# A change to a kernel

A Trainium2 kernel in Tile. Each change is traced through the code before it is run; then its result is given, and at the end why.

## The inputs

From the reference program:

~~~python
D_MODEL = 1024
BATCH = 1
SEQ = 1024
DEPTH = 1
D_MIX = D_MODEL
D_CONV = D_MIX // 2
CONV_GROUPS = 8
D_GLA = D_MIX - D_CONV
GLA_HEADS = 4
HEAD_V = D_GLA // GLA_HEADS
HEAD_K = HEAD_V // 2
D_GLA_K = GLA_HEADS * HEAD_K
GATE_RANK = 16
GATE_NORMALIZER = 16.0
CHUNK = 64
D_FF = 2816
CONV_WIDTH = 3
EPS = 1e-6
SPLIT_SIZES = (D_CONV, D_CONV, D_CONV,
               D_GLA_K, D_GLA_K, D_GLA, D_GLA,
               GATE_RANK, GATE_RANK)
D_IN = sum(SPLIT_SIZES)
kernel_name = "hybrid_shortconv_gla_convffn_encoder"
_drawn_inputs = setup_inputs
def setup_inputs(seed: int = 0) -> dict:
    key = jax.random.key(seed)
    ks = jax.random.split(key, 20)
    f32 = jnp.float32
    nrm = lambda k, shape, scale: jax.random.normal(k, shape, f32) * scale
    gain = lambda k, shape: 1.0 + 0.05 * jax.random.normal(k, shape, f32)
    return {
        "x": jax.random.normal(ks[0], (BATCH, SEQ, D_MODEL), f32),
        "norm_mix_pre": gain(ks[1], (DEPTH, D_MODEL)),
        "norm_mix_post": gain(ks[2], (DEPTH, D_MODEL)),
        "norm_ffn_pre": gain(ks[3], (DEPTH, D_MODEL)),
        "norm_ffn_post": gain(ks[4], (DEPTH, D_MODEL)),
        "w_in": nrm(ks[5], (DEPTH, D_MODEL, D_IN), D_MODEL ** -0.5),
        "conv_a": nrm(ks[6], (DEPTH, CONV_WIDTH, D_CONV), CONV_WIDTH ** -0.5),
        "gate_up_fwd": nrm(ks[7], (DEPTH, GATE_RANK, D_GLA_K), GATE_RANK ** -0.5),
        "gate_bias_fwd": nrm(ks[8], (DEPTH, D_GLA_K), 0.1),
        "gate_up_bwd": nrm(ks[9], (DEPTH, GATE_RANK, D_GLA_K), GATE_RANK ** -0.5),
        "gate_bias_bwd": nrm(ks[10], (DEPTH, D_GLA_K), 0.1),
        "gla_head_norm": gain(ks[11], (DEPTH, HEAD_V)),
        "w_out": nrm(ks[12], (DEPTH, D_MIX, D_MODEL), D_MIX ** -0.5),
        "w_up": nrm(ks[13], (DEPTH, D_MODEL, 2 * D_FF), D_MODEL ** -0.5),
        "conv_ffn": nrm(ks[14], (DEPTH, CONV_WIDTH, 2 * D_FF), CONV_WIDTH ** -0.5),
        "w_down": nrm(ks[15], (DEPTH, D_FF, D_MODEL), D_FF ** -0.5),
    }
def setup_inputs(seed=0):
    import zlib
    import numpy as np
    out = dict(_drawn_inputs(seed))
    spreads = {}
    factors = {'gate_bias_fwd': 4.621, 'gate_bias_bwd': 4.306}
    for name, (base, spread) in spreads.items():
        noise = np.random.default_rng([zlib.crc32(name.encode()), seed]).standard_normal(out[name].shape)
        drawn = base * np.exp(spread * noise) if base else spread * noise
        out[name] = jnp.asarray(drawn.astype(out[name].dtype))
    for name, factor in factors.items():
        out[name] = (out[name] * factor).astype(out[name].dtype)
    return out
~~~

## The kernel

This version passes the check below.

~~~python
from contextlib import ExitStack
import concourse.bass as bass
import concourse.tile as tile
from concourse import mybir
from concourse.masks import make_identity
from concourse._compat import with_exitstack
F32 = mybir.dt.float32
F32R = mybir.dt.float32r
I32 = mybir.dt.int32
AF = mybir.ActivationFunctionType
ALU = mybir.AluOpType
PSUM = bass.MemoryType.PSUM
DRAM = bass.MemoryType.DRAM
P = 128
D = 1024
L = 1024
KT = D // P
NT = L // P
HALF = 512
HEADS = 4
DK = 64
DV = 128
CH = 64
NC = L // CH
RANK = 16
FF = 2816
NFC = FF // P
EPS = 1e-6
O_GB, O_GC, O_GV, O_Q, O_K, O_V, O_GO, O_LR = 0, 512, 1024, 1536, 1792, 2048, 2560, 3072
VR = 544
VH = VR // 2
NQ = NFC // 2
@with_exitstack
def kernel_body(
    ctx: ExitStack,
    tc: tile.TileContext,
    x: bass.AP,
    norm_mix_pre: bass.AP,
    norm_mix_post: bass.AP,
    norm_ffn_pre: bass.AP,
    norm_ffn_post: bass.AP,
    w_in: bass.AP,
    conv_a: bass.AP,
    gate_up_fwd: bass.AP,
    gate_bias_fwd: bass.AP,
    gate_up_bwd: bass.AP,
    gate_bias_bwd: bass.AP,
    gla_head_norm: bass.AP,
    w_out: bass.AP,
    w_up: bass.AP,
    conv_ffn: bass.AP,
    w_down: bass.AP,
    out: bass.AP,
):
    nc = tc.nc
    x = x[0]
    out = out[0]
    w_in = w_in[0].rearrange("(k p) n -> p k n", p=P)
    w_out = w_out[0]
    w_up = w_up[0].rearrange("(k p) n -> p k n", p=P)
    w_down = w_down[0]
    cpool = ctx.enter_context(tc.tile_pool(name="cpool", bufs=1))
    actp = ctx.enter_context(tc.tile_pool(name="actp", bufs=4))
    ypool = ctx.enter_context(tc.tile_pool(name="ypool", bufs=8))
    wpool = ctx.enter_context(tc.tile_pool(name="wpool", bufs=6))
    rawp = ctx.enter_context(tc.tile_pool(name="rawp", bufs=3))
    psp = ctx.enter_context(tc.tile_pool(name="psp", bufs=4, space=PSUM))
    dramp = ctx.enter_context(tc.tile_pool(name="dramp", bufs=8, space=DRAM))
    def ps_tile(name):
        return psp.tile([P, 1024], F32, tag="ps", name=name)
    def act_tile(name):
        return actp.tile([P, KT, HALF], F32R, tag="act", name=name)
    ident = cpool.tile([P, P], F32, tag="ident", name="ident")
    make_identity(nc, ident)
    eps = cpool.tile([P, 1], F32, tag="eps", name="eps")
    nc.vector.memset(eps, EPS)
    small = ctx.enter_context(tc.tile_pool(name="small", bufs=4))
    pinned = [False]
    def keep(ins):
        return tc.keep_in_program_order(ins) if pinned[0] else ins
    def rstd_of(ss, width, rest=None):
        n = ss.shape[1]
        v = small.tile([P, n], F32, tag=f"rv{n}", name="rv")
        a = small.tile([P, n], F32, tag=f"rs{n}", name="rs")
        t = small.tile([P, n], F32, tag=f"rt{n}", name="rt")
        bias = eps[:, 0:1] if rest is None else rest
        keep(nc.scalar.activation(a, ss, AF.Ln, bias=bias, scale=1.0 / width))
        keep(nc.vector.tensor_scalar(v, ss, 1.0 / width, bias, op0=ALU.mult, op1=ALU.add))
        keep(nc.scalar.activation(a, a, AF.Exp, scale=-0.5))
        if n == 1:
            keep(nc.vector.scalar_tensor_tensor(t, a, v[:, 0:1], a, op0=ALU.mult, op1=ALU.mult))
        else:
            nc.vector.tensor_mul(t, a, a)
            nc.vector.tensor_mul(t, t, v)
        keep(nc.vector.tensor_scalar(t, t, -0.5, 1.5, op0=ALU.mult, op1=ALU.add))
        keep(nc.vector.tensor_mul(a, a, t))
        return a
    def gain_tile(pool, g, name, bufs):
        t = pool.tile([P, D], F32, tag=name, name=name, bufs=bufs)
        nc.sync.dma_start(out=t, in_=g[0:1, :].broadcast_to([P, D]))
        return t
    def split_weight(raw, shape, name, pool=None, tag="w"):
        pool = pool or wpool
        hi = pool.tile(shape, F32R, tag=tag, name=name + "h")
        lo = pool.tile(shape, F32R, tag=tag, name=name + "l")
        nc.scalar.copy(hi, raw)
        nc.vector.tensor_sub(lo, raw, hi.bitcast(F32))
        return hi, lo
    def load_cols(pieces, name):
        n = sum(w for _, _, w in pieces)
        raw = rawp.tile([P, KT, n], F32, tag="raw", name=name + "r")
        o = 0
        for src, c0, w in pieces:
            nc.sync.dma_start(out=raw[:, :, o : o + w], in_=src[:, :, c0 : c0 + w])
            o += w
        return split_weight(raw, [P, KT, n], name)
    def act_table(name):
        tc.keep_in_program_order(nc.scalar.preload_act_table_set(name))
    def feature_chunk_halves(w, act, name, apart=False):
        wh, wl = w
        ps = ps_tile(name)
        for hf in range(2):
            if apart and hf:
                ps = ps_tile(name + "b")
            o = ps[:, hf * HALF : (hf + 1) * HALF]
            xh, xl = act[hf]
            for k in range(KT):
                keep(nc.tensor.matmul(o, wh[:, k, :], xh[:, k, :], start=(k == 0), stop=False))
                keep(nc.tensor.matmul(o, wh[:, k, :], xl[:, k, :], start=False, stop=False))
                keep(nc.tensor.matmul(o, wl[:, k, :], xh[:, k, :], start=False, stop=(k == KT - 1)))
                if k == KT // 2 - 1:
                    yield
            yield ps
    between = []
    def feature_chunk(w, act, name):
        wh, wl = w
        ps = ps_tile(name)
        o = [ps[:, hf * HALF : (hf + 1) * HALF] for hf in range(2)]
        for k in range(KT):
            for a, wt in ((0, wh), (1, wh), (0, wl)):
                for hf in range(2):
                    nc.tensor.matmul(o[hf], wt[:, k, :], act[hf][a][:, k, :], start=(k == 0 and wt is wh and a == 0),
                                     stop=(k == KT - 1 and wt is wl))
            if between:
                between.pop(0)()
        return ps
    def transpose_steps(h, act, t, name, parts=1):
        hi, lo = act[t // 4]
        sl = slice((t % 4) * P, (t % 4 + 1) * P)
        pieces = []
        for i in range(parts):
            ks = slice(i * KT // parts, (i + 1) * KT // parts)
            ps = ps_tile(f"{name}_{i}")[:, 0 : D // parts].rearrange("p (k t) -> p k t", t=P)
            for k in range(ks.start, ks.stop):
                keep(nc.tensor.transpose(ps[:, k - ks.start, :], h[:, k * P : (k + 1) * P], ident))
            pieces.append((ks, ps))
        yield
        for ks, ps in pieces:
            keep(nc.scalar.copy(hi[:, ks, sl], ps))
        yield
        for ks, ps in pieces:
            keep(nc.vector.tensor_sub(lo[:, ks, sl], ps, hi[:, ks, sl].bitcast(F32)))
    def transpose_split(h, act, t, name, parts=1):
        for _ in transpose_steps(h, act, t, name, parts):
            pass
    hT = [(act_tile(f"hTh{i}"), act_tile(f"hTl{i}")) for i in range(2)]
    mix = ExitStack()
    gp = mix.enter_context(tc.tile_pool(name="gp", bufs=1))
    V = [gp.tile([P, HEADS * DV], F32, tag=f"V{t}", name=f"V{t}") for t in range(NT)]
    lrT = gp.tile([96, L], F32R, tag="lrT", name="lrT")
    NPB = 21
    prm = cpool.tile([P, P + NPB], F32, tag="prm", name="prm")
    act_table("natural_log_exp_and_others")
    with ExitStack() as n1:
        np_ = n1.enter_context(tc.tile_pool(name="np", bufs=2))
        xts = [np_.tile([P, D], F32, tag="x", name=f"x{t}", bufs=4) for t in range(NT)]
        lr96 = np_.tile([P, NT, 96], F32R, tag="lr96", name="lr96", bufs=1)
        def load_x(t):
            nc.sync.dma_start(out=xts[t], in_=x[t * P : (t + 1) * P, :])
        def load_vr(i):
            pool = rawp if i < 3 else np_
            raw = pool.tile([P, 2, VR], F32, tag="raw", name=f"vr{i}r", bufs=3 if i < 3 else 1)
            nc.sync.dma_start(out=raw[:, :, 0:512], in_=w_in[:, 2 * i : 2 * i + 2, O_V : O_V + 512])
            nc.sync.dma_start(out=raw[:, :, 512:VR], in_=w_in[:, 2 * i : 2 * i + 2, O_LR : O_LR + 32])
            return raw
        load_x(0)
        g1 = gain_tile(np_, norm_mix_pre, "g1", 1)
        vraw = [load_vr(0), load_vr(1)]
        load_x(1)
        vraw += [load_vr(2), load_vr(3)]
        load_x(2)
        load_x(3)
        hs = [None] * NT
        def vr_tiles(i):
            pool = wpool if i < 3 else np_
            return [pool.tile([P, 2, VR], F32R, tag="w", name=f"vr{i}{c}") for c in "hl"]
        vrw = [vr_tiles(i) for i in range(4)]
        def split_hi(i):
            keep(nc.scalar.copy(vrw[i][0], vraw[i]))
        def split_lo(i):
            keep(nc.vector.tensor_sub(vrw[i][1], vraw[i], vrw[i][0].bitcast(F32)))
        def norm_stats(t):
            hs[t] = h = np_.tile([P, D], F32, tag="h", name=f"h{t}")
            ss = small.tile([P, 1], F32, tag="ss", name=f"ss{t}")
            keep(nc.scalar.activation(h, xts[t], AF.Square, accum_out=ss))
            return rstd_of(ss, D)
        def norm_scale(t, rs, parts=1):
            for i in range(parts):
                r = slice(i * D // parts, (i + 1) * D // parts)
                keep(nc.vector.scalar_tensor_tensor(hs[t][:, r], xts[t][:, r], rs[:, 0:1], g1[:, r],
                                                    op0=ALU.mult, op1=ALU.mult))
        def proj_v(t, order):
            ps = ps_tile(f"pv{t}")
            th, tl = hT[t // 4]
            sl = slice((t % 4) * P, (t % 4 + 1) * P)
            for j, (k, i) in enumerate(order):
                wh, wl = vrw[k // 2]
                a, w = ((th, wh), (tl, wh), (th, wl))[i]
                for n in range(2):
                    keep(nc.tensor.matmul(ps[:, n * 512 : n * 512 + VH], a[:, k, sl],
                                          w[:, k % 2, n * VH : (n + 1) * VH],
                                          start=(j == 0), stop=(j == 3 * KT - 1)))
                yield
            nc.scalar.copy(V[t][:, 0:VH], ps[:, 0:VH])
            nc.scalar.copy(V[t][:, VH:512], ps[:, 512 : 512 + 512 - VH])
            lr = ps[:, 512 + 512 - VH : 512 + VH]
            z = lr96[:, t, :]
            nc.vector.tensor_copy(z[:, 0:32], lr)
            nc.vector.tensor_sub(z[:, 32:64], lr, z[:, 0:32].bitcast(F32))
            nc.vector.tensor_copy(z[:, 64:96], z[:, 0:32].bitcast(F32))
        def take(it, n):
            for _ in range(n):
                next(it, None)
        pinned[0] = True
        rs = norm_stats(0)
        norm_scale(0, rs, 2)
        split_hi(0)
        split_lo(0)
        transpose_split(hs[0], hT, 0, "tx0", 2)
        split_hi(1)
        split_lo(1)
        norm_scale(1, norm_stats(1))
        split_hi(2)
        order = [(0, 0), (1, 0), (0, 2), (1, 2), (2, 0), (3, 0), (0, 1), (1, 1), (2, 1), (3, 1), (2, 2), (3, 2)]
        order += [(k, i) for ks in ((4, 5), (6, 7)) for i in (0, 1) for k in ks] + [(k, 2) for k in range(4, KT)]
        pv = proj_v(0, order)
        take(pv, 16)
        ht = transpose_steps(hs[1], hT, 1, "tx1")
        take(ht, 1)
        split_hi(3)
        split_lo(2)
        take(ht, 1)
        split_lo(3)
        take(ht, 1)
        norm_scale(2, norm_stats(2))
        take(pv, 9)
        order = [(k, i) for i in (0, 2, 1) for k in range(KT)]
        for t in range(1, NT):
            pv = proj_v(t, order)
            if t == 1:
                take(pv, 12)
            if t + 2 < NT:
                norm_scale(t + 2, norm_stats(t + 2))
            if t + 1 < NT:
                transpose_split(hs[t + 1], hT, t + 1, f"tx{t + 1}")
            if t + 3 < NT:
                load_x(t + 3)
            take(pv, 25)
            if t == 2:
                pinned[0] = False
        stk = np_.tile([P, 2, P], F32, tag="stk", name="stk", bufs=1)
        cf = conv_ffn[0].rearrange("t (r p) -> (t r) p", p=P)
        nc.sync.dma_start(out=stk[:, 0, :], in_=cf[0:P, :])
        nc.sync.dma_start(out=stk[0:4, 1, :], in_=cf[P : P + 4, :])
        nc.sync.dma_start(out=stk[4:16, 1, :], in_=conv_a[0].rearrange("t (r p) -> (t r) p", p=P))
        nc.sync.dma_start(out=stk[16:17, 1, :], in_=gla_head_norm[0:1, :])
        nc.sync.dma_start(out=stk[17:21, 1, 0:DK], in_=gate_bias_fwd[0].rearrange("(h p) -> h p", p=DK))
        nc.sync.dma_start(out=stk[17:21, 1, DK:P], in_=gate_bias_bwd[0].rearrange("(h p) -> h p", p=DK))
        pp = ps_tile("pprm")
        nc.tensor.transpose(pp[:, 0:P], stk[:, 0, :], ident)
        nc.tensor.transpose(pp[:, P : P + NPB], stk[0:NPB, 1, :], ident[0:NPB, 0:NPB])
        nc.vector.tensor_copy(prm, pp[:, 0 : P + NPB])
        pt = ps_tile("plr")
        for t in range(NT):
            nc.tensor.transpose(pt[0:96, t * P : (t + 1) * P], lr96[:, t, :].bitcast(F32), ident)
        nc.vector.tensor_copy(lrT, pt[0:96, :])
    def ffn_tap(t, r):
        return prm[:, t * 44 + r : t * 44 + r + 1]
    def conv_tap(t, r):
        return prm[:, 132 + t * 4 + r : 132 + t * 4 + r + 1]
    g_head = prm[:, 144:145]
    def gate_bias(h):
        return prm[:, 145 + h : 146 + h]
    up_raw = gp.tile([32, HEADS, P], F32, tag="upraw", name="upraw")
    up96 = gp.tile([96, HEADS, P], F32R, tag="up96", name="up96")
    nc.gpsimd.memset(up_raw, 0.0)
    nc.sync.dma_start(out=up_raw[0:RANK, :, 0:DK], in_=gate_up_fwd[0].rearrange("r (h d) -> r h d", d=DK))
    nc.sync.dma_start(out=up_raw[RANK : 2 * RANK, :, DK:P], in_=gate_up_bwd[0].rearrange("r (h d) -> r h d", d=DK))
    nc.vector.tensor_copy(up96[0:32], up_raw)
    nc.vector.tensor_copy(up96[32:64], up_raw)
    nc.vector.tensor_sub(up96[64:96], up_raw, up96[0:32].bitcast(F32))
    mask = gp.tile([P, 2, CH], I32, tag="mask", name="mask")
    rst = gp.tile([P, NC, CH], F32, tag="rst", name="rst")
    rstv = rst.rearrange("p c i -> p (c i)")
    Am = gp.tile([P, 2, HALF], F32, tag="Am", name="Am")
    mtmp = Am.rearrange("p a i -> p (a i)")[:, 0 : 2 * CH].rearrange("p (a i) -> p a i", a=2)
    nc.gpsimd.memset(mtmp, 1.0)
    for hf in range(2):
        r = slice(hf * CH, (hf + 1) * CH)
        nc.gpsimd.affine_select(out=mtmp[r, 0, :], in_=mtmp[r, 0, :], pattern=[[1, CH]], base=0,
                                channel_multiplier=-1, compare_op=ALU.is_ge, fill=0.0)
        nc.gpsimd.affine_select(out=mtmp[r, 1, :], in_=mtmp[r, 1, :], pattern=[[-1, CH]], base=0,
                                channel_multiplier=1, compare_op=ALU.is_ge, fill=0.0)
    nc.vector.tensor_copy(mask, mtmp)
    nc.gpsimd.memset(rst, 1.0)
    nc.gpsimd.memset(rst[0:DK, :, 0:1], 0.0)
    nc.gpsimd.memset(rst[DK:P, :, CH - 1 : CH], 0.0)
    nc.gpsimd.memset(Am, 0.0)
    mp = mix.enter_context(tc.tile_pool(name="mp", bufs=1))
    def unit(tag, name, dt=F32, bufs=1):
        return mp.tile([P, L], dt, tag=tag, name=name, bufs=bufs)
    yT = [None] * KT
    def gla_head(h):
        w = load_cols([(w_in, O_Q + h * DK, DK), (w_in, O_K + h * DK, DK)], f"qk{h}")
        ps = feature_chunk(w, hT, f"pqk{h}")
        qd = unit("qd", f"qd{h}", bufs=2)
        kd = unit("kd", f"kd{h}")
        nc.scalar.activation(qd[0:DK], ps[0:DK], AF.Copy, scale=DK ** -0.5)
        nc.scalar.activation(qd[DK:P], ps[0:DK], AF.Copy, scale=DK ** -0.5)
        nc.vector.tensor_copy(kd[0:DK], ps[DK:P])
        nc.scalar.copy(kd[DK:P], ps[DK:P])
        yield
        pg = ps_tile(f"pg{h}")
        for hf in range(2):
            nc.tensor.matmul(pg[:, hf * HALF : (hf + 1) * HALF], up96[:, h, :], lrT[:, hf * HALF : (hf + 1) * HALF],
                             start=True, stop=True)
        m = unit("m", f"m{h}")
        cum = unit("cum", f"cum{h}")
        nc.scalar.activation(cum, pg, AF.Abs, bias=gate_bias(h))
        nc.vector.tensor_scalar(m, pg, gate_bias(h), 0.0, op0=ALU.add, op1=ALU.min)
        nc.scalar.activation(cum, cum, AF.Exp, scale=-1.0)
        nc.scalar.activation(cum, cum, AF.Ln, bias=1.0)
        nc.vector.tensor_sub(m, m, cum)
        nc.vector.tensor_tensor_scan(cum[0:DK], rstv[0:DK], m[0:DK], 0.0, op0=ALU.mult, op1=ALU.add)
        nc.vector.tensor_tensor_scan(cum[DK:P, ::-1], rstv[DK:P, ::-1], m[DK:P, ::-1], 0.0, op0=ALU.mult, op1=ALU.add)
        cl = small.tile([P, NC], F32, tag="cl", name=f"cl{h}")
        dec = small.tile([P, NC], F32, tag="dec", name=f"dec{h}")
        cumv = cum.rearrange("p (c i) -> p c i", i=CH)
        nc.vector.tensor_copy(cl[0:DK], cumv[0:DK, :, CH - 1])
        nc.vector.tensor_copy(cl[DK:P], cumv[DK:P, :, 0])
        s = 1.0 / 16.0
        nc.scalar.activation(dec, cl, AF.Exp, scale=s)
        kin = unit("kin", f"kin{h}")
        nc.scalar.activation(m, cum, AF.Exp, scale=s)
        nc.scalar.activation(kin, cum, AF.Exp, scale=-s)
        nc.vector.tensor_sub(cumv, cl.unsqueeze(2).to_broadcast([P, NC, CH]), cumv)
        nc.scalar.activation(cum, cum, AF.Exp, scale=s)
        nc.vector.tensor_mul(qd, qd, m)
        nc.vector.tensor_mul(kin, kin, kd)
        nc.vector.tensor_mul(cum, cum, kd)
        yield
        pk = ps_tile(f"pko{h}")
        for t in range(NT):
            nc.tensor.transpose(pk[:, t * P : (t + 1) * P], cum[:, t * P : (t + 1) * P], ident)
        koT = unit("koT", f"koT{h}")
        nc.scalar.copy(koT, pk)
        A = mp.tile([P, HALF], F32, tag="A", name=f"A{h}")
        S = mp.tile([P, NC, DV], F32, tag="S", name=f"S{h}")
        nc.gpsimd.memset(S[0:DK, 0, :], 0.0)
        nc.gpsimd.memset(S[DK:P, NC - 1, :], 0.0)
        tiles = {}
        def scores(i):
            if i == 0:
                tiles["sc"] = ps_tile(f"sc{h}")
            sc = tiles["sc"]
            for c in range(4 * i, 4 * i + 4):
                r = slice((c % 2) * CH, (c % 2 + 1) * CH)
                tk = slice(c * CH, (c + 1) * CH)
                for d in range(2):
                    dr = slice(d * DK, (d + 1) * DK)
                    o0 = d * HALF + (c // 2) * CH
                    nc.tensor.matmul(sc[r, o0 : o0 + CH], kin[dr, tk], qd[dr, tk], start=True, stop=True)
            if i == 3:
                for d in range(2):
                    nc.vector.copy_predicated(
                        Am[:, d, :].rearrange("p (c i) -> p c i", i=CH),
                        mask[:, d : d + 1, :].to_broadcast([P, NC // 2, CH]),
                        sc[:, d * HALF : (d + 1) * HALF].rearrange("p (c i) -> p c i", i=CH))
                nc.vector.tensor_add(A, Am[:, 0, :], Am[:, 1, :])
        def states(i):
            b = i // 2
            if i % 2 == 0:
                tiles["kv"] = ps_tile(f"kv{h}_{b}")
            kv = tiles["kv"]
            for c8 in range(4 * (i % 2), 4 * (i % 2) + 4):
                t = b * 4 + c8 // 2
                par = c8 % 2
                r = slice(par * CH, (par + 1) * CH)
                o0 = par * HALF + (c8 // 2) * DV
                nc.tensor.matmul(kv[:, o0 : o0 + DV], koT[r, t * P : (t + 1) * P], V[t][r, h * DV : (h + 1) * DV],
                                 start=True, stop=True)
            if i % 2 == 0:
                return
            kvv = kv.rearrange("p (a i d) -> p a i d", a=2, d=DV)
            for par in range(2):
                lo_c = b * 8 + par
                n = 4 if lo_c + 6 + 1 <= NC - 1 else 3
                nc.scalar.copy(S[0:DK, lo_c + 1 : lo_c + 1 + 2 * n - 1 : 2, :], kvv[0:DK, par, 0:n, :])
                i0 = 1 if lo_c == 0 else 0
                c0 = lo_c + 2 * i0
                n = 4 - i0
                nc.scalar.copy(S[DK:P, c0 - 1 : c0 - 1 + 2 * n - 1 : 2, :], kvv[DK:P, par, i0:4, :])
            if b == 1:
                scan()
        def step_f(c):
            nc.vector.scalar_tensor_tensor(S[0:DK, c + 1, :], S[0:DK, c, :], dec[0:DK, c : c + 1], S[0:DK, c + 1, :],
                                           op0=ALU.mult, op1=ALU.add)
        def step_b(c):
            nc.vector.scalar_tensor_tensor(S[DK:P, c - 1, :], S[DK:P, c, :], dec[DK:P, c : c + 1], S[DK:P, c - 1, :],
                                           op0=ALU.mult, op1=ALU.add)
        def scan():
            for c in range(1, 8):
                step_f(c)
            for i in range(8, 15):
                step_b(NC + 6 - i)
                step_f(i)
            for c in range(7, 0, -1):
                step_b(c)
        for step, i in ((scores, 0), (states, 0), (states, 1), (states, 2), (states, 3), (scores, 1), (scores, 2), (scores, 3)):
            between.append(lambda step=step, i=i: step(i))
        yield
        po = ps_tile(f"po{h}")
        for c in range(NC):
            par = c % 2
            r = slice(par * CH, (par + 1) * CH)
            t = c // 2
            o = po[r, t * DV : (t + 1) * DV]
            nc.tensor.matmul(o, qd[:, c * CH : (c + 1) * CH], S[:, c, :], start=True, stop=False)
            nc.tensor.matmul(o, A[r, t * CH : (t + 1) * CH], V[t][r, h * DV : (h + 1) * DV], start=False, stop=True)
        on = unit("sq", f"on{h}")
        ov = on.rearrange("p (t d) -> p t d", d=DV)
        nc.scalar.activation(on, po, AF.Square)
        ss = small.tile([P, NT], F32, tag="ssh", name=f"ssh{h}")
        nc.vector.reduce_sum(out=ss, in_=ov, axis=mybir.AxisListType.X)
        rs = rstd_of(ss, DV)
        nc.vector.tensor_mul(ov, po.rearrange("p (t d) -> p t d", d=DV), rs.unsqueeze(2).to_broadcast([P, NT, DV]))
        yield
        pt = ps_tile(f"pot{h}")
        for t in range(NT):
            nc.tensor.transpose(pt[:, t * P : (t + 1) * P], on[:, t * P : (t + 1) * P], ident)
        nc.vector.scalar_tensor_tensor(yT[4 + h], pt, g_head, yT[4 + h], op0=ALU.mult, op1=ALU.mult)
    def swish_gate(h):
        w = load_cols([(w_in, O_GO + h * P, P)], f"go{h}")
        ps = feature_chunk(w, hT, f"pgo{h}")
        yT[4 + h] = ypool.tile([P, L], F32, tag="y", name=f"yT{4 + h}")
        nc.scalar.activation(yT[4 + h], ps, AF.Silu)
    def conv_tile(j, last):
        w = load_cols([(w_in, O_GC + j * P, P)], f"gc{j}")
        ps = feature_chunk(w, hT, f"pgc{j}")
        c = unit("cc", f"c{j}")
        nc.scalar.copy(c, ps)
        yield
        w = load_cols([(w_in, O_GV + j * P, P)], f"gv{j}")
        ps = feature_chunk(w, hT, f"pgv{j}")
        nc.vector.tensor_mul(c, c, ps)
        u = unit("cu", f"u{j}")
        nc.scalar.activation(u, c, AF.Copy, scale=conv_tap(1, j))
        nc.vector.scalar_tensor_tensor(u[:, 1:L], c[:, 0 : L - 1], conv_tap(0, j), u[:, 1:L], op0=ALU.mult, op1=ALU.add)
        nc.vector.scalar_tensor_tensor(u[:, 0 : L - 1], c[:, 1:L], conv_tap(2, j), u[:, 0 : L - 1],
                                       op0=ALU.mult, op1=ALU.add)
        yield
        w = load_cols([(w_in, O_GB + j * P, P)], f"gb{j}")
        yT[j] = ypool.tile([P, L], F32, tag="y", name=f"yT{j}")
        if last:
            pinned[0] = True
            for i, ps in enumerate(feature_chunk_halves(w, hT, f"pgb{j}", True)):
                if i % 2:
                    r = slice(i // 2 * HALF, (i // 2 + 1) * HALF)
                    nc.vector.tensor_mul(yT[j][:, r], u[:, r], ps[:, r])
            pinned[0] = False
        else:
            nc.vector.tensor_mul(yT[j], u, feature_chunk(w, hT, f"pgb{j}"))
    def conv_steps():
        for j in range(4):
            yield from conv_tile(j, j == 3)
            yield
    fill = conv_steps()
    gla = [gla_head(h) for h in range(HEADS)]
    for h in range(HEADS):
        swish_gate(h)
    act_table("natural_log_exp_and_others")
    next(gla[0])
    next(gla[0])
    next(fill)
    next(gla[1])
    for h in range(HEADS):
        next(gla[h])
        next(fill)
        if h + 1 < HEADS:
            next(gla[h + 1])
        next(fill)
        next(gla[h])
        if h + 2 < HEADS:
            next(gla[h + 2])
        else:
            next(fill, None)
        next(gla[h], None)
    for _ in fill:
        pass
    mix.close()
    ffn = ctx.enter_context(ExitStack())
    act2 = ffn.enter_context(tc.tile_pool(name="act2", bufs=3))
    w2p = ffn.enter_context(tc.tile_pool(name="w2p", bufs=4))
    def act2_tile(name, shape=(P, KT, HALF)):
        return act2.tile(list(shape), F32R, tag="act2", name=name)
    def split(hi, lo, src):
        nc.scalar.copy(hi, src)
        nc.vector.tensor_sub(lo, src, hi.bitcast(F32))
    korder = [4, 5, 6, 7, 0, 1, 2, 3]
    wo_h = [act2_tile(f"woh{g}", (P, 4, D)) for g in range(2)]
    wo_l = act2_tile("wol0", (P, 4, D))
    wo = {}
    for i, k in enumerate(korder):
        raw = rawp.tile([P, D], F32, tag="raw", name=f"wo{k}r")
        nc.sync.dma_start(out=raw, in_=w_out[k * P : (k + 1) * P, :])
        lo = wo_l[:, i, :] if i < 4 else w2p.tile([P, D], F32R, tag="w", name=f"wol{k}")
        wo[k] = (wo_h[i // 4][:, i % 4, :], lo)
        split(*wo[k], raw)
    yS = [(act_tile(f"yh{i}"), act_tile(f"yl{i}")) for i in range(2)]
    def split_y(hf):
        for k in korder:
            split(yS[hf][0][:, k, :], yS[hf][1][:, k, :], yT[k][:, hf * HALF : (hf + 1) * HALF])
    x2d = [dramp.tile([P, D], F32, tag="x2d", name=f"x2d{t}") for t in range(NT)]
    ep = ExitStack()
    op = ep.enter_context(tc.tile_pool(name="op", bufs=2))
    gpost = gain_tile(op, norm_mix_post, "gpost", 1)
    g2 = gain_tile(op, norm_ffn_pre, "g2", 1)
    hn = [None] * NT
    def row_tile(name):
        return ypool.tile([P, D], F32, tag="y", name=name)
    def w_out_tile(t):
        xt = op.tile([P, D], F32, tag="xr", name=f"xr{t}")
        nc.sync.dma_start(out=xt, in_=x[t * P : (t + 1) * P, :])
        ps = ps_tile(f"pw{t}")
        yh, yl = yS[t // 4]
        sl = slice((t % 4) * P, (t % 4 + 1) * P)
        for i, k in enumerate(korder):
            wh, wl = wo[k]
            for q, (a, w) in enumerate(((yh, wh), (yh, wl), (yl, wh))):
                for n in range(2):
                    ins = nc.tensor.matmul(ps[:, n * HALF : (n + 1) * HALF], a[:, k, sl], w[:, n * HALF : (n + 1) * HALF],
                                           start=(i == 0 and q == 0), stop=(i == KT - 1 and q == 2))
                    if t == 0:
                        tc.keep_in_program_order(ins)
        tmp = row_tile(f"tmp{t}")
        hn[t] = tmp
        ss = small.tile([P, 1], F32, tag="ss", name=f"ssy{t}")
        nc.scalar.activation(tmp, ps, AF.Square, accum_out=ss)
        rs = rstd_of(ss, D)
        x2 = row_tile(f"x2_{t}")
        nc.vector.scalar_tensor_tensor(x2, ps, rs[:, 0:1], gpost, op0=ALU.mult, op1=ALU.mult)
        nc.vector.tensor_add(x2, x2, xt)
        nc.sync.dma_start(out=x2d[t], in_=x2)
        ss = small.tile([P, 1], F32, tag="ss", name=f"ssx{t}")
        nc.scalar.activation(tmp, x2, AF.Square, accum_out=ss)
        rs = rstd_of(ss, D)
        nc.vector.scalar_tensor_tensor(tmp, x2, rs[:, 0:1], g2, op0=ALU.mult, op1=ALU.mult)
    b1 = []
    sums = [None] * 4
    b22 = [None] * 2
    def h2_transpose(t):
        ps = ps_tile(f"tx2_{t}").rearrange("p (k t) -> p k t", t=P)
        for k in range(KT):
            nc.tensor.transpose(ps[:, k, :], hn[t][:, k * P : (k + 1) * P], ident)
        i = t % 4
        sl = slice(i * P, (i + 1) * P)
        if t == 0:
            b1.extend((act_tile("b1h"), act_tile("b1l")))
        if t < 4:
            split(b1[0][:, :, sl], b1[1][:, :, sl], ps)
            return
        if i % 2 == 0:
            b22[i // 2] = row_tile(f"b22_{i}").rearrange("p (i k t) -> p i k t", i=2, t=P)
        last = b22[i // 2][:, i % 2]
        sums[i] = row_tile(f"sums{i}").rearrange("p (k t) -> p k t", t=P)
        t3, t2 = sums[i][:, 0:4], sums[i][:, 4:8]
        nc.scalar.copy(last, ps[:, 4:8, :])
        nc.vector.tensor_sub(t3, last, ps[:, 0:4, :])
        nc.vector.tensor_add(t2, t3, b1[0][:, 0:4, sl].bitcast(F32))
        nc.vector.tensor_add(t2, t2, b1[1][:, 0:4, sl].bitcast(F32))
    split_y(0)
    w_out_tile(0)
    split_y(1)
    for t in range(1, 5):
        w_out_tile(t)
    h2_transpose(0)
    h2_transpose(1)
    w_out_tile(5)
    h2_transpose(2)
    h2_transpose(3)
    n_w = [0]
    def w_tile(name, shape):
        n_w[0] += 1
        pool = wpool if n_w[0] % 10 < 6 else w2p
        return pool.tile(shape, F32R, tag="w", name=name)
    def product(o, a, b, start):
        (ah, al), (bh, bl) = a, b
        for k in range(4):
            for q, (w, m) in enumerate(((ah, bh), (ah, bl), (al, bh))):
                nc.tensor.matmul(o, w[:, k, :], m[:, k, :], start=start and k == 0 and q == 0, stop=k == 3 and q == 2,
                                 skip_group_check=True)
    def load_chunk(r):
        raw = rawp.tile([P, KT, P], F32, tag="raw", name=f"u{r}r")
        nc.sync.dma_start(out=raw, in_=w_up[:, :, r * P : (r + 1) * P])
        return raw
    def split_gate(c, rg):
        h, l = (w_tile(f"ug{c}{x}", [P, KT, P]) for x in "hl")
        split(h, l, rg)
        return (h[:, 0:4], l[:, 0:4]), (h[:, 4:8], l[:, 4:8])
    def split_sums(c, z, name):
        h, l = (w_tile(f"us{c}{name}{x}", [P, 2, 4, P]) for x in "hl")
        split(h, l, z)
        return (h[:, 0], l[:, 0]), (h[:, 1], l[:, 1])
    def split_last(c, rv):
        w = w_tile(f"uv{c}", [P, 2, 4, P])
        split(w[:, 0], w[:, 1], rv[:, 4:8, :])
        return w[:, 0], w[:, 1]
    def weight_sums(c, rg, rv):
        s12, s34 = (sp.tile([P, 2, 4, P], F32, tag="s", name=f"us{c}{x}") for x in ("12", "34"))
        nc.gpsimd.tensor_add(s12[:, 0], rv[:, 0:4, :], rv[:, 4:8, :])
        nc.gpsimd.tensor_sub(s34[:, 0], rg[:, 0:4, :], rv[:, 0:4, :])
        nc.gpsimd.tensor_sub(s12[:, 1], s12[:, 0], rg[:, 0:4, :])
        nc.gpsimd.tensor_sub(s34[:, 1], rg[:, 4:8, :], s12[:, 1])
        return s12, s34
    pair = {}
    N_EARLY = 3
    def begin_loads(c):
        pair.setdefault(c, {}).update(rg=load_chunk(c), rv=load_chunk(NFC + c))
    def begin(c, gate_alone=False):
        if gate_alone:
            pair[c] = dict(rg=load_chunk(c))
        else:
            begin_loads(c)
        pair[c]["a11"], pair[c]["a12"] = split_gate(c, pair[c]["rg"])
    def first(c, cv=None):
        s = pair[c]
        s["ab"] = ab = ps_tile(f"pab{c}")
        s["cv"] = row_tile(f"cv{c}") if cv is None else cv
        product(ab[:, 0:HALF], s["a11"], (b1[0][:, 0:4], b1[1][:, 0:4]), True)
        nc.scalar.copy(s["cv"][:, 0:HALF], ab[:, 0:HALF])
    def second(c):
        s = pair[c]
        product(s["ab"][:, 0:HALF], s["a12"], (b1[0][:, 4:8], b1[1][:, 4:8]), False)
    begin(0)
    w_out_tile(6)
    h2_transpose(4)
    begin(1, True)
    begin(2, True)
    w_out_tile(7)
    ep.close()
    sp = ffn.enter_context(tc.tile_pool(name="sp", bufs=3))
    def early_cv(c):
        return sp.tile([P, D], F32, tag="z", bufs=2, name=f"cv{c}")
    h2_transpose(5)
    first(0)
    h2_transpose(6)
    first(1, early_cv(1))
    h2_transpose(7)
    second(0)
    first(2, early_cv(2))
    second(1)
    second(2)
    T = {}
    def block_tile(n, name):
        T[n] = act_tile(name) if n in (1, 2) else act2_tile(name)
        v = T[n].rearrange("p (a k) t -> p a k t", a=2)
        T[n] = (v[:, 0], v[:, 1])
        return T[n]
    def split_block(n, src):
        h, l = block_tile(n, f"t{n}")
        for i in range(4):
            sl = slice(i * P, (i + 1) * P)
            split(h[:, :, sl], l[:, :, sl], src(i))
    def last_block(i):
        return b22[i // 2][:, i % 2]
    def sum_1(i):
        t1, t2 = sums[i][:, 0:4], sums[i][:, 4:8]
        nc.vector.tensor_sub(t1, last_block(i), t2)
        return t1
    def sum_4(i):
        sl = slice(i * P, (i + 1) * P)
        t4 = sums[i][:, 4:8]
        nc.gpsimd.tensor_sub(t4, b1[0][:, 4:8, sl].bitcast(F32), t4)
        nc.gpsimd.tensor_add(t4, t4, b1[1][:, 4:8, sl].bitcast(F32))
        return t4
    def sum_weights(c):
        s = pair[c]
        s["s12"], s["s34"] = weight_sums(c, s["rg"], s["rv"])
    sum_weights(0)
    split_block(2, lambda i: sums[i][:, 4:8])
    pair[0]["s1"], pair[0]["s2"] = split_sums(0, pair[0]["s12"], "a")
    split_block(3, lambda i: sums[i][:, 0:4])
    pair[0]["s3"], pair[0]["s4"] = split_sums(0, pair[0]["s34"], "b")
    split_block(1, sum_1)
    split_block(4, sum_4)
    pair[0]["a22"] = split_last(0, pair[0]["rv"])
    split_block(5, last_block)
    act_d = [dramp.tile([P, 7, HALF], F32, tag="actd", name=f"actd{q}", bufs=NQ) for q in range(NQ)]
    wd_d = [dramp.tile([P, 4, HALF], F32, tag="wdd", name=f"wdd{q}", bufs=NQ) for q in range(NQ)]
    odd = {}
    cpair = [None]
    def dwconv(r, src, name):
        u = row_tile(name)
        nc.scalar.activation(u, src, AF.Copy, scale=ffn_tap(1, r))
        nc.vector.scalar_tensor_tensor(u[:, 1:L], src[:, 0 : L - 1], ffn_tap(0, r), u[:, 1:L], op0=ALU.mult, op1=ALU.add)
        nc.vector.scalar_tensor_tensor(u[:, 0 : L - 1], src[:, 1:L], ffn_tap(2, r), u[:, 0 : L - 1],
                                       op0=ALU.mult, op1=ALU.add)
        return u
    def sixth(c):
        s = pair[c]
        product(s["ab"][:, HALF:L], s["s2"], T[2], True)
        s["cg"] = row_tile(f"cg{c}")
        nc.vector.tensor_add(s["cg"][:, HALF:L], s["cv"][:, 0:HALF], s["ab"][:, HALF:L])
    def up(c):
        s = pair[c]
        n = c + 1
        t = pair.setdefault(n, {}) if n < NFC else None
        if t is not None:
            begin_loads(n)
            sum_weights(n)
        if c % 2 == 0:
            cpair[0] = ps_tile(f"pc{c}")
        pc = cpair[0][:, (c % 2) * HALF : (c % 2 + 1) * HALF]
        lo, hi = slice(0, HALF), slice(HALF, L)
        early = c < N_EARLY
        if not early:
            first(c)
        ab, cv = s["ab"], s["cv"]
        pa, pb = ab[:, 0:HALF], ab[:, HALF:L]
        if not early or c == 0:
            sixth(c)
        cg = s["cg"]
        if t is not None and "a11" not in t:
            t["a11"], t["a12"] = split_gate(n, t["rg"])
        if not early:
            second(c)
        if n < N_EARLY:
            t["s1"], t["s2"] = split_sums(n, t["s12"], "a")
            sixth(n)
        nc.scalar.copy(cg[:, lo], pa)
        product(pb, s["s3"], T[3], False)
        nc.vector.tensor_add(cv[:, hi], cv[:, lo], pb)
        if t is not None and n >= N_EARLY:
            t["s1"], t["s2"] = split_sums(n, t["s12"], "a")
        product(pc, s["s1"], T[1], True)
        nc.vector.tensor_add(cv[:, hi], cv[:, hi], pc)
        product(pb, s["a22"], T[4], False)
        nc.vector.tensor_add(cv[:, lo], cv[:, lo], pb)
        if t is not None:
            t["s3"], t["s4"] = split_sums(n, t["s34"], "b")
        product(pc, s["s4"], T[5], False)
        nc.vector.tensor_add(cg[:, hi], cg[:, hi], pc)
        if t is not None:
            t["a22"] = split_last(n, t["rv"])
        del pair[c]
        uv = dwconv(NFC + c, cv, f"uv{c}")
        ug = dwconv(c, cg, f"uu{c}")
        nc.scalar.activation(ug, ug, AF.Silu)
        nc.vector.tensor_mul(ug, ug, uv)
        q = c // 2
        if c % 2 == 0:
            odd[q] = ug
            nc.sync.dma_start(out=act_d[q][:, 0, :], in_=ug[:, lo])
            return
        a1, a2 = odd[q], ug
        nc.sync.dma_start(out=act_d[q][:, 1:3, :].rearrange("p a t -> p (a t)"), in_=a2)
        z12, z34 = (sp.tile([P, 2, HALF], F32, tag="z", bufs=2, name=f"as{q}{x}") for x in ("12", "34"))
        nc.vector.tensor_add(z12[:, 0], a1[:, hi], a2[:, hi])
        nc.vector.tensor_sub(z12[:, 1], z12[:, 0], a1[:, lo])
        nc.vector.tensor_sub(z34[:, 0], a1[:, lo], a1[:, hi])
        nc.vector.tensor_sub(z34[:, 1], a2[:, lo], z12[:, 1])
        nc.sync.dma_start(out=act_d[q][:, 3:5, :], in_=z12)
        nc.sync.dma_start(out=act_d[q][:, 5:7, :], in_=z34)
    def down_sums(q):
        w1, w2 = (rawp.tile([P, D], F32, tag="raw", name=f"wd{2 * q + i}r") for i in range(2))
        for i, w in enumerate((w1, w2)):
            nc.sync.dma_start(out=w, in_=w_down[(2 * q + i) * P : (2 * q + i + 1) * P, :])
        lo, hi = slice(0, HALF), slice(HALF, D)
        z12, z34 = (sp.tile([P, 2, HALF], F32, tag="z", bufs=2, name=f"ws{q}{x}") for x in ("12", "34"))
        nc.gpsimd.tensor_sub(z12[:, 0], w1[:, hi], w1[:, lo])
        nc.gpsimd.tensor_sub(z34[:, 0], w2[:, hi], w1[:, hi])
        nc.gpsimd.tensor_sub(z12[:, 1], w2[:, hi], z12[:, 0])
        nc.gpsimd.tensor_sub(z34[:, 1], w2[:, lo], z12[:, 1])
        nc.sync.dma_start(out=wd_d[q][:, 0:2, :], in_=z12)
        nc.sync.dma_start(out=wd_d[q][:, 2:4, :], in_=z34)
    for c in range(NFC):
        up(c)
        if c % 2:
            down_sums(c // 2)
    act_table("natural_log_exp_and_others")
    gpost2 = sp.tile([P, D], F32, tag="s", name="gpost2")
    nc.sync.dma_start(out=gpost2, in_=norm_ffn_post[0:1, :].broadcast_to([P, D]))
    which = {1: (0, None, 0, 0), 2: (1, None, 1, 0), 3: (6, None, 1, HALF), 4: (2, 3), 5: (3, 0), 6: (4, 1), 7: (5, 2)}
    n_op, n_raw = [0], [0]
    def operands(m, q, tile=None):
        n_raw[0] += 1
        if n_raw[0] % 5 < 3:
            raw = rawp.tile([P, 2, HALF], F32, tag="raw", name=f"d{m}_{q}r")
        else:
            raw = sp.tile([P, 2, HALF], F32, tag="z", bufs=2, name=f"d{m}_{q}r")
        w = which[m]
        nc.sync.dma_start(out=raw[:, 0, :], in_=act_d[q][:, w[0], :])
        if w[1] is None:
            r = (2 * q + w[2]) * P
            nc.sync.dma_start(out=raw[:, 1, :], in_=w_down[r : r + P, w[3] : w[3] + HALF])
        else:
            nc.sync.dma_start(out=raw[:, 1, :], in_=wd_d[q][:, w[1], :])
        if m == 1 and q < 4:
            h, l = (w_tile(f"d{m}_{q}{x}", [P, 2, HALF]) for x in "hl")
        else:
            if q % 2 == 0:
                n_op[0] += 1
                open_tile[0] = act2_tile(f"d{m}_{q}") if n_op[0] % 7 in (1, 3, 5) else act_tile(f"d{m}_{q}")
            b = open_tile[0][:, 4 * (q % 2) : 4 * (q % 2) + 4, :]
            h, l = b[:, 0:2], b[:, 2:4]
        split(h, l, raw)
        return h, l
    open_tile = [None]
    def passes(o, h, l, t, start, stop, r=slice(0, HALF)):
        sl = slice(t * P, (t + 1) * P)
        for i, (a, b) in enumerate(((h, h), (h, l), (l, h))):
            nc.tensor.matmul(o, a[:, 0, sl], b[:, 1, r], start=start and i == 0, stop=stop and i == 2,
                             skip_group_check=True)
    def big_product(m, banks, start):
        for q in range(NQ):
            h, l = operands(m, q)
            for t in range(4):
                passes(banks[t], h, l, t, start and q == 0, q == NQ - 1)
    def four_banks(name):
        tiles = [ps_tile(f"{name}{i}") for i in range(2)]
        return [tiles[t // 2][:, (t % 2) * HALF : (t % 2 + 1) * HALF] for t in range(4)]
    lo, hi = slice(0, HALF), slice(HALF, D)
    y = [row_tile(f"y{t}") for t in range(NT)]
    pa = four_banks("pda")
    big_product(1, pa, True)
    for t in range(4):
        nc.scalar.copy(y[4 + t][:, lo], pa[t])
    pb = four_banks("pdb")
    big_product(6, pb, True)
    for t in range(4):
        nc.vector.tensor_add(y[t][:, hi], y[4 + t][:, lo], pb[t])
    big_product(2, pa, False)
    for t in range(4):
        nc.scalar.copy(y[t][:, lo], pa[t])
    big_product(7, pb, False)
    for t in range(4):
        nc.vector.tensor_add(y[4 + t][:, hi], y[4 + t][:, lo], pb[t])
    pa = four_banks("pdc")
    big_product(5, pa, True)
    for t in range(4):
        nc.vector.tensor_add(y[4 + t][:, hi], y[4 + t][:, hi], pa[t])
    big_product(4, pb, False)
    for t in range(4):
        nc.vector.tensor_add(y[4 + t][:, lo], y[4 + t][:, lo], pb[t])
    ops3 = [operands(3, q) for q in range(NQ)]
    def out_tile(t):
        x2 = sp.tile([P, D], F32, tag="s", name=f"x2r{t}")
        nc.sync.dma_start(out=x2, in_=x2d[t])
        o = w_tile(f"o{t}", [P, D]).bitcast(F32)
        yg = w_tile(f"yg{t}", [P, D]).bitcast(F32)
        ss = small.tile([P, 3], F32, tag="ssf", name=f"ssf{t}")
        return x2, o, yg, ss
    def finish(t, x2, yg, o, rs):
        for r in (lo, hi) if t == 3 else (slice(0, D),):
            nc.vector.scalar_tensor_tensor(o[:, r], yg[:, r], rs[:, 0:1], x2[:, r], op0=ALU.mult, op1=ALU.add)
            nc.sync.dma_start(out=out[t * P : (t + 1) * P, r], in_=o[:, r])
    for t in range(4, NT):
        x2, o, yg, ss = out_tile(t)
        nc.scalar.activation(o, y[t], AF.Square, accum_out=ss[:, 0:1])
        nc.gpsimd.tensor_mul(yg, y[t], gpost2)
        finish(t, x2, yg, o, rstd_of(ss[:, 0:1], D))
    for t in range(4):
        x2, o, yg, ss = out_tile(t)
        nc.scalar.activation(o[:, lo], y[t][:, lo], AF.Square, accum_out=ss[:, 0:1])
        nc.gpsimd.tensor_mul(yg[:, lo], y[t][:, lo], gpost2[:, lo])
        rest = eps[:, 0:1]
        edges = (0, 256, HALF) if t == 3 else (0, HALF)
        n_p = len(edges) - 1
        for i, (e0, e1) in enumerate(zip(edges, edges[1:])):
            r = slice(HALF + e0, HALF + e1)
            bank, fresh = pa[t], t == 3 and i == 1
            if fresh:
                nc.vector.tensor_add(y[t][:, r], y[t][:, r], bank[:, e0:e1])
                bank = ps_tile("pdl")
            for q in range(NQ):
                passes(bank[:, e0:e1], *ops3[q], t, fresh and q == 0, q == NQ - 1, slice(e0, e1))
            nc.vector.tensor_add(y[t][:, r], y[t][:, r], bank[:, e0:e1])
            nc.scalar.activation(o[:, r], y[t][:, r], AF.Square, accum_out=ss[:, i + 1 : i + 2])
            mul = nc.vector.tensor_mul if t == 3 and i == n_p - 1 else nc.gpsimd.tensor_mul
            s1 = ss[:, i : i + 1]
            nc.vector.tensor_scalar(s1, s1, 1.0 / D, rest, op0=ALU.mult, op1=ALU.add)
            rest = s1
            mul(yg[:, r], y[t][:, r], gpost2[:, r])
        finish(t, x2, yg, o, rstd_of(ss[:, n_p : n_p + 1], D, rest))
    ffn.close()
_INS = ['x', 'norm_mix_pre', 'norm_mix_post', 'norm_ffn_pre', 'norm_ffn_post', 'w_in', 'conv_a',
        'gate_up_fwd', 'gate_bias_fwd', 'gate_up_bwd', 'gate_bias_bwd', 'gla_head_norm',
        'w_out', 'w_up', 'conv_ffn', 'w_down']
_OUTS = [((1, 1024, 1024), 'float32')]
def kernel(**inputs):
    import numpy as _np
    import concourse.bacc as _bacc
    import concourse.tile as _tile
    from concourse import mybir as _mybir
    from concourse.bass_utils import run_bass_kernel_spmd as _run
    nc = _bacc.Bacc("TRN2", target_bir_lowering=False, num_devices=1, dynamic_dma_scratch_size=1024)
    arrays, args = {}, []
    for name in _INS:
        a = _np.ascontiguousarray(inputs[name])
        arrays[f"in_{name}_dram"] = a
        args.append(nc.dram_tensor(f"in_{name}_dram", a.shape, _mybir.dt.from_np(a.dtype), kind="ExternalInput").ap())
    for i, (shape, dtype) in enumerate(_OUTS):
        dt = _mybir.dt.from_np(_np.dtype(dtype))
        args.append(nc.dram_tensor(f"out_{i}_dram", shape, dt, kind="ExternalOutput").ap())
    with _tile.TileContext(nc) as tc:
        kernel_body(tc, *args)
    r = _run(nc, [arrays], core_ids=[0])
    got = tuple(r.results[0][f"out_{i}_dram"] for i in range(len(_OUTS)))
    return got[0]
~~~

## The check

Each version is built for the chip and then run in the instruction-level simulator with its race detector on. The run must end, and the outputs must be finite and agree with the reference within bounds. A version can fail by a data race, a semaphore race, a deadlock, NaN or inf, wrong values, a read of memory that it has not written, or a refusal by the build. The simulator fills memory that was never written with NaN and refuses most reads of bytes that still belong to an earlier tile. Tile gives a tile its slot at its first write; tiles of one tag take their slots in the order in which the code first writes them, while other ready work may be reordered; a deadlock over slots is found when the kernel is built. The race detector takes semaphore waits and drains, with what follows from them, as order. Queue order serves between TensorE's matmuls and transposes, except in the row-tile case below; on another engine it does not order a compute instruction's write after an earlier compute instruction's read, whatever the distance. It also counts as data races, when nothing orders them, two engines on one PSUM bank and 32-partition quadrant, reads included; two matmuls from different row tiles of one tiling mode into one bank and quadrant; and two Pool instructions in which different Q7 cores both read or both write the same 16 partitions, the cores being counted from each operand's start partition. A wait on an engine's compute instruction covers its earlier compute instructions. Most reads of SBUF or PSUM bytes last written under another tensor's name are refused, padding included.

## Change 1, to the kernel above

~~~diff
--- before.py
+++ after.py
@@ -728,6 +728,8 @@
         if t is not None:
             begin_loads(n)
             sum_weights(n)
+        if c >= N_EARLY and (c % 2 == 1 or c == NFC - 2):
+            down_sums(c // 2 - 1 if c % 2 else NQ - 1)
         if c % 2 == 0:
             cpair[0] = ps_tile(f"pc{c}")
         pc = cpair[0][:, (c % 2) * HALF : (c % 2 + 1) * HALF]
@@ -774,7 +776,7 @@
             return
         a1, a2 = odd[q], ug
         nc.sync.dma_start(out=act_d[q][:, 1:3, :].rearrange("p a t -> p (a t)"), in_=a2)
-        z12, z34 = (sp.tile([P, 2, HALF], F32, tag="z", bufs=2, name=f"as{q}{x}") for x in ("12", "34"))
+        z12, z34 = (row_tile(f"as{q}{x}").rearrange("p (a t) -> p a t", a=2) for x in ("12", "34"))
         nc.vector.tensor_add(z12[:, 0], a1[:, hi], a2[:, hi])
         nc.vector.tensor_sub(z12[:, 1], z12[:, 0], a1[:, lo])
         nc.vector.tensor_sub(z34[:, 0], a1[:, lo], a1[:, hi])
@@ -795,8 +797,6 @@
         nc.sync.dma_start(out=wd_d[q][:, 2:4, :], in_=z34)
     for c in range(NFC):
         up(c)
-        if c % 2:
-            down_sums(c // 2)
     act_table("natural_log_exp_and_others")
     gpost2 = sp.tile([P, D], F32, tag="s", name="gpost2")
     nc.sync.dma_start(out=gpost2, in_=norm_ffn_post[0:1, :].broadcast_to([P, D]))
~~~

### Trace

1. The hunks in order.
 - Hunk 1, in `up(c)`: after `sum_weights(n)` it calls `down_sums` for odd c ≥ 3 and for c = 20. It touches tag "raw" (rawp, 3 slots), tag "z" (sp, 2 slots), `wd_d` and the GpSimd and SP queues.
 - Hunk 2: `as{q}12` and `as{q}34` move from tag "z" to tag "y" (ypool, 8 slots), viewed as [128, 2, 512].
 - Hunk 3: the call of `down_sums(c // 2)` after each odd `up(c)` goes.

2. Is each q of 0..10 produced exactly once? c = 3 gives 3//2 − 1 = 0, c = 5 gives 1, c = 11 gives 4, c = 19 gives 8, c = 20 = `NFC - 2` gives `NQ - 1` = 10, and c = 21 gives 9. c = 1 fails `c >= N_EARLY`. All eleven are written, once each, before `operands` reads `wd_d[q]`. The last w_down row is (2·10+1)·128+128 = 2816, the tensor's edge.

3. Names: `down_sums` is defined below `up` but above the loop that calls `up`, so the lookup succeeds. Its `lo, hi` are its own locals. Its input is only `w_down`, so no q depends on activations of chunk c.

4. Shapes of hunk 2: `row_tile` gives [128, 1024] fp32, 4 KiB per partition; the view has a=2, t=512. `act_d[q][:, 3:5, :]` is [128, 2, 512], equal to the DMA source. Both halves of each view are written by the four vector instructions before their DMA. VectorE on SBUF fp32 is legal, and no tile grows: tag "y" already has 4 KiB slots.

5. Can tag "y" overfill? In `up(1)`, before the new tiles, `ug0` is held in `odd`, `cg2` exists from `sixth(2)`, and `uv1` and `ug1` are made. `cv1` is in tag "z"; `cg1` is dead after `dwconv`. Adding as0's two tiles gives six at most where they are first written, seven with `cg1` still draining. For c = 11: `ug10`, `cv11`, `cg11`, `uv11`, `ug11`, then two more, again at most seven. At the end the eight `y[t]` wait for readers that all precede them. Eight slots cover this.

6. Tag "z": `cv1` and `cv2` hold both slots until `dwconv` of `up(1)` and `up(2)`. The first new user is `down_sums(0)` in `up(3)`, after both. Within one call two tiles are used, and the next call follows their DMAs. The pressure falls here.

7. Tag "raw" is the tight place. At c = 3, `begin_loads(4)` takes two slots, `rg` and `rv`; then `w1` takes the third, and `w2` needs a fourth. Does `w2` wait for something that waits for it? `rg` is read by `sum_weights(4)`, already earlier, and by `split_gate(n, t["rg"])`, which comes later in the code than `down_sums`. So `w2` waits on a later instruction.

8. Follow that edge. `split_gate(4)` copies on ScalarE and subtracts on VectorE into "w" tiles. Their slots are freed by earlier matmuls, on operands split before. Between lie `first(3)` and `sixth(3)`, needing `b1`, `T[2]`, `s2` and row tiles, none from `w1`, `w2` or `ws0`. In `down_sums` the blocked instructions are the DMA of `w2` and the stores to `wd_d` on SP and the GpSimd subtractions that need `w2`; `split_gate` uses neither queue. Its `rg` load precedes `w2` on SP, so even with each queue kept in code order there is no cycle. The next "raw" tile, `rg(5)`, comes after `w2`, so the tag's order holds.

9. Would the build still refuse a slot freed by later code? Other ready work may be scheduled past it. The original `as0` second tile likewise needed `cv2`, last read in `up(2)`; the dependency here is acyclic on its own account. At c = 20 the same four appear; at c = 21 `t` is None and only `w1`, `w2` are live.

10. GpSimd neighbours: `sum_weights(n)` comes before the four subtractions, so s12 and s34 are not held up. Each subtraction runs on all 128 partitions, and per the Trainium skill's GPSIMD page core k owns partitions 16k to 16k+15, so no core reads another's partitions. Tile supplies the waits for reuse of `w1`, `w2` and the z tiles, and for the DRAM tiles `wd_d` and `act_d`.

11. Values: the formulas are unchanged, only placement and time of production. The riskiest new access is the load of `w2` into a fourth "raw" tile; `split_gate(n, t["rg"])`, independent of it, frees the slot. A pass is forecast, with a slot deadlock the remaining risk.

Verdict before the run: it passes the check (chance of passing: 86 in 100).

### Result

The version passed the check.

## Why change 1 passed

A near version deadlocked:

~~~text
DeadlockException: Deadlock detected!
Tile ws012_3803 (needed by I-3805, InstTensorTensor from kernel.py::791) is waiting for a slot of tag 'z' of pool 'sp' (bufs=2); all of that tag's slots are held by cv1_3613, cv2_3654.
Tile u24r_3917 (needed by I-3918, InstDMACopy from kernel.py::614) is waiting for a slot of tag 'raw' of pool 'rawp' (bufs=3); all of that tag's slots are held by u2r_3915, wd0r_3799, wd1r_3800.
If the tiles on a line above must be live at the same time, raise bufs= for their tag or give some of them another tag.
  line 924, in kernel: with _tile.TileContext(nc) as tc:
~~~

From that version to this one:

~~~diff
--- before.py
+++ after.py
@@ -729,6 +729,7 @@
             begin_loads(n)
             sum_weights(n)
+        if c >= N_EARLY and (c % 2 == 1 or c == NFC - 2):
+            down_sums(c // 2 - 1 if c % 2 else NQ - 1)
         if c % 2 == 0:
-            down_sums(c // 2)
             cpair[0] = ps_tile(f"pc{c}")
         pc = cpair[0][:, (c % 2) * HALF : (c % 2 + 1) * HALF]
~~~

The risk was slots, not arithmetic. `cv1` and `cv2` come from `early_cv`, which takes both slots of tag "z" until their last reads in `up(1)` and `up(2)`. `down_sums` needs "z" for its `ws` tiles and holds two "raw" slots meanwhile. The guard `c >= N_EARLY` puts the first call in `up(3)`, after those reads.

The near version called `down_sums(c // 2)` under `if c % 2 == 0`, hence already in `up(0)`. Its message says `ws012` waits on `cv1` and `cv2`, while `u24r` (the `NFC + c` load for chunk 2, made in `up(1)`) waits on `u2r`, `wd0r` and `wd1r`. Without `u24r`, `sum_weights(2)` and so `sixth(2)` in `up(1)` cannot run. `cv2` is last read in `up(2)`, whose products need chunk 2's sums. `cv1` is last read by `dwconv` of `up(1)`, which writes `uv1`; that tile of tag "y" is first written after `cg2`, which `sixth(2)` writes.

At c = 3 the fourth "raw" tile, `w2`, waits for the two readers of `rg`, `sum_weights(n)` and `split_gate(n, t["rg"])`, and neither needs anything from `w1`, `w2` or the `ws` tiles. The rule that the message illustrates: a slot wait must not depend on its own waiter.

On a chip. No chip run of this version is shown, and a pass in the simulator leaves that open.

The trace in hindsight. The forecast was right. Step 6 closes the risk that the near run exposes: the first "z" use by `down_sums` falls in `up(3)`, after `cv1` and `cv2`. Steps 7 and 8 close the other one, four "raw" tiles on three slots.

Recounted: eleven calls cover q 0 to 10; the last row is 2816; tag "y" peaks at seven of eight in `up(1)` as listed.

Step 9's doubt, whether the build accepts a slot freed by later code, is settled by the build succeeding. No step rests on left-out lines.

To carry over. When a call that takes pool slots is moved earlier in a software-pipelined loop, list which tiles still hold those tags at the first trip, and check that none of their last readers needs a slot the moved call holds.
